# Reordering of the last experts' tensor-engine work, filler matmuls in the final expert, and an earlier gain multiply in the output tail

A Trainium2 kernel in Tile, reviewed for correctness before it was run.

## The reference

~~~python
import math
import jax, jax.numpy as jnp
from jax import lax
import numpy as np
D_MODEL = 1024
BATCH = 1
SEQ = 256
DEPTH = 1
GRID_W = 64
CTX_LEN = 256
D_MIX = D_MODEL
D_FOURIER = D_MIX // 4
FOURIER_GROUPS = 4
D_FG = D_FOURIER // FOURIER_GROUPS
HEAD_DIM = 64
NA_HEADS = (D_MIX // 2) // HEAD_DIM
D_NA = NA_HEADS * HEAD_DIM
D_CONV = D_MIX - D_FOURIER - D_NA
CONV_WIDTH = 3
D_IN_PROJ = D_FOURIER + 3 * D_NA + 3 * D_CONV
NA_KH = 8
NA_KW = 16
NA_QB = 16
NA_KB = 32
N_GROUPS = 4
EXPERTS_PER_GROUP = 8
N_EXPERTS = N_GROUPS * EXPERTS_PER_GROUP
TOP_K = 2
D_EXPERT = 512
EPS = 1e-6
NEG_INF = -1e30
kernel_name = "hybrid_fourier_natten_shortconv_hmoe_dit"
def rms_norm(x, gain):
    xf = x.astype(jnp.float32)
    y = xf * lax.rsqrt(jnp.mean(xf * xf, axis=-1, keepdims=True) + EPS)
    return (y * gain.astype(jnp.float32)).astype(x.dtype)
def split_in(u):
    o = [D_FOURIER, D_FOURIER + D_NA, D_FOURIER + 2 * D_NA, D_FOURIER + 3 * D_NA,
         D_FOURIER + 3 * D_NA + D_CONV, D_FOURIER + 3 * D_NA + 2 * D_CONV]
    f, q, k, v, gb, gc, h = jnp.split(u, o, axis=-1)
    heads = lambda t: t.reshape(*t.shape[:-1], NA_HEADS, HEAD_DIM)
    return f, heads(q), heads(k), heads(v), gb, gc, h
def fourier_mix(f):
    b, n, _ = f.shape
    fg = f.reshape(b, n, FOURIER_GROUPS, D_FG).astype(jnp.float32)
    out = jnp.fft.fft2(fg, axes=(1, 3), norm="ortho").real
    return out.reshape(b, n, D_FOURIER).astype(f.dtype)
def short_conv(h, w):
    return lax.conv_general_dilated(
        h, w[:, None, :].astype(h.dtype), window_strides=(1,), padding=((1, 1),),
        dimension_numbers=("NWC", "WIO", "NWC"), feature_group_count=h.shape[-1])
def na_latent(q, k, v, kc, vc, rpb):
    b, n, h, dh = q.shape
    rows = n // GRID_W
    kh = min(NA_KH, rows)
    ncb = GRID_W // NA_QB
    r = jnp.arange(rows)
    row_start = jnp.clip(r - kh // 2, 0, rows - kh)
    row_idx = row_start[:, None] + jnp.arange(kh)[None, :]
    cols = jnp.arange(GRID_W)
    col_start = jnp.clip(cols - NA_KW // 2, 0, GRID_W - NA_KW)
    band_start = jnp.clip(col_start[::NA_QB], 0, GRID_W - NA_KB)
    band_idx = band_start[:, None] + jnp.arange(NA_KB)[None, :]
    qcol = cols.reshape(ncb, NA_QB)
    qcs = col_start.reshape(ncb, NA_QB)
    kcol = band_idx[:, None, :]
    valid = (kcol >= qcs[..., None]) & (kcol < qcs[..., None] + NA_KW)
    roff = row_idx - r[:, None] + (NA_KH - 1)
    coff = jnp.clip(kcol - qcol[..., None] + (NA_KW - 1), 0, 2 * NA_KW - 2)
    bias = rpb[:, roff[:, None, None, :, None], coff[None, :, :, None, :]]
    qg = q.reshape(b, rows, ncb, NA_QB, h, dh)
    kg = k.reshape(b, rows, GRID_W, h, dh)
    vg = v.reshape(b, rows, GRID_W, h, dh)
    ri = row_idx[:, :, None, None]
    ci = band_idx[None, None]
    kb = kg[:, ri, ci]
    vb = vg[:, ri, ci]
    s_loc = jnp.einsum("brcqhd,brkcjhd->bhrcqkj", qg, kb).astype(jnp.float32)
    s_loc = jnp.where(valid[:, :, None, :], s_loc + bias.astype(jnp.float32), NEG_INF)
    s_ctx = jnp.einsum("brcqhd,blhd->bhrcql", qg, kc).astype(jnp.float32)
    kj = kh * NA_KB
    s = jnp.concatenate([s_loc.reshape(*s_loc.shape[:5], kj), s_ctx], axis=-1)
    p = jax.nn.softmax(s, axis=-1).astype(v.dtype)
    p_loc = p[..., :kj].reshape(s_loc.shape)
    p_ctx = p[..., kj:]
    o = (jnp.einsum("bhrcqkj,brkcjhd->brcqhd", p_loc, vb)
         + jnp.einsum("bhrcql,blhd->brcqhd", p_ctx, vc))
    return o.reshape(b, n, h * dh)
def na_context(qc, kc, vc):
    s = jnp.einsum("blhd,bmhd->bhlm", qc, kc).astype(jnp.float32)
    p = jax.nn.softmax(s, axis=-1).astype(vc.dtype)
    o = jnp.einsum("bhlm,bmhd->blhd", p, vc)
    return o.reshape(*o.shape[:2], D_NA)
def mix_out(f, attn, conv, w_fourier, w_out):
    return jnp.concatenate([fourier_mix(f) @ w_fourier, attn, conv], axis=-1) @ w_out
def hier_moe(t, w_rg, b_rg, w_re, b_re, w_gate, w_up, w_down):
    n_tok = t.shape[0]
    g_logits = (t @ w_rg + b_rg).astype(jnp.float32)
    g_prob = jax.nn.softmax(g_logits, axis=-1)
    g_idx = jnp.argmax(g_logits, axis=-1)
    g_w = jnp.take_along_axis(g_prob, g_idx[:, None], axis=-1)
    e_logits = (t @ w_re + b_re).astype(jnp.float32).reshape(n_tok, N_GROUPS, EXPERTS_PER_GROUP)
    e_sel = jnp.take_along_axis(e_logits, g_idx[:, None, None], axis=1)[:, 0]
    top_v, top_i = lax.top_k(e_sel, TOP_K)
    pair_w = g_w * jax.nn.softmax(top_v, axis=-1)
    expert_id = g_idx[:, None] * EXPERTS_PER_GROUP + top_i
    combine = jnp.sum(jax.nn.one_hot(expert_id, N_EXPERTS, dtype=jnp.float32)
                      * pair_w[..., None], axis=1).astype(t.dtype)
    y = jnp.zeros_like(t)
    for e in range(N_EXPERTS):
        he = jax.nn.silu(t @ w_gate[e]) * (t @ w_up[e])
        y = y + combine[:, e:e + 1] * (he @ w_down[e])
    return y
def trunk_layer(x, xc, mod_x, mod_c, norm1, norm2, w_in, w_fourier, w_conv, rpb, w_out,
                w_rg, b_rg, w_re, b_re, w_gate, w_up, w_down, last):
    b, n, d = x.shape
    l = xc.shape[1]
    sh1, sc1, g1, sh2, sc2, g2 = jnp.split(mod_x[:, None, :], 6, axis=-1)
    csh1, csc1, cg1, csh2, csc2, cg2 = jnp.split(mod_c, 6, axis=-1)
    scale = 1.0 / math.sqrt(HEAD_DIM)
    ux = (rms_norm(x, norm1) * (1 + sc1) + sh1) @ w_in
    uc = (rms_norm(xc, norm1) * (1 + csc1) + csh1) @ w_in
    fx, qx, kx, vx, bx, cx, hx = split_in(ux)
    fc, qc, kc, vc, bc, cc, hc = split_in(uc)
    attn_x = na_latent(qx * scale, kx, vx, kc, vc, rpb)
    conv_x = bx * short_conv(cx * hx, w_conv)
    x = x + g1 * mix_out(fx, attn_x, conv_x, w_fourier, w_out)
    if not last:
        attn_c = na_context(qc * scale, kc, vc)
        conv_c = bc * short_conv(cc * hc, w_conv)
        xc = xc + cg1 * mix_out(fc, attn_c, conv_c, w_fourier, w_out)
    hx2 = rms_norm(x, norm2) * (1 + sc2) + sh2
    if last:
        y = hier_moe(hx2.reshape(-1, d), w_rg, b_rg, w_re, b_re, w_gate, w_up, w_down)
        x = x + g2 * y.reshape(b, n, d)
    else:
        hc2 = rms_norm(xc, norm2) * (1 + csc2) + csh2
        tok = jnp.concatenate([hx2.reshape(-1, d), hc2.reshape(-1, d)], axis=0)
        y = hier_moe(tok, w_rg, b_rg, w_re, b_re, w_gate, w_up, w_down)
        x = x + g2 * y[:b * n].reshape(b, n, d)
        xc = xc + cg2 * y[b * n:].reshape(b, l, d)
    return x, xc
def setup_inputs(seed: int = 0) -> dict:
    key = jax.random.key(seed)
    ks = jax.random.split(key, 24)
    d = D_MODEL
    nrm = lambda k, shape, s: jax.random.normal(k, shape, jnp.float32) * s
    return {
        "x": nrm(ks[0], (BATCH, SEQ, d), 1.0),
        "c": nrm(ks[1], (BATCH, d), 1.0),
        "ctx": nrm(ks[2], (BATCH, CTX_LEN, d), 1.0),
        "c_ctx": nrm(ks[3], (d,), 1.0),
        "w_ada": nrm(ks[4], (DEPTH, d, 6 * d), 0.5 * d ** -0.5),
        "b_ada": nrm(ks[5], (DEPTH, 6 * d), 0.02),
        "norm1": 1.0 + nrm(ks[6], (DEPTH, d), 0.05),
        "norm2": 1.0 + nrm(ks[7], (DEPTH, d), 0.05),
        "w_in": nrm(ks[8], (DEPTH, d, D_IN_PROJ), d ** -0.5),
        "w_fourier": nrm(ks[9], (DEPTH, D_FOURIER, D_FOURIER), D_FOURIER ** -0.5),
        "w_conv": nrm(ks[10], (DEPTH, CONV_WIDTH, D_CONV), CONV_WIDTH ** -0.5),
        "rpb": nrm(ks[11], (DEPTH, NA_HEADS, 2 * NA_KH - 1, 2 * NA_KW - 1), 0.1),
        "w_out": nrm(ks[12], (DEPTH, D_MIX, d), D_MIX ** -0.5),
        "w_rg": nrm(ks[13], (DEPTH, d, N_GROUPS), d ** -0.5),
        "b_rg": nrm(ks[14], (DEPTH, N_GROUPS), 0.01),
        "w_re": nrm(ks[15], (DEPTH, d, N_EXPERTS), d ** -0.5),
        "b_re": nrm(ks[16], (DEPTH, N_EXPERTS), 0.01),
        "w_gate": nrm(ks[17], (DEPTH, N_EXPERTS, d, D_EXPERT), d ** -0.5),
        "w_up": nrm(ks[18], (DEPTH, N_EXPERTS, d, D_EXPERT), d ** -0.5),
        "w_down": nrm(ks[19], (DEPTH, N_EXPERTS, D_EXPERT, d), D_EXPERT ** -0.5),
        "norm_final": 1.0 + nrm(ks[20], (d,), 0.05),
    }
def reference(x, c, ctx, c_ctx, w_ada, b_ada, norm1, norm2, w_in, w_fourier, w_conv, rpb,
              w_out, w_rg, b_rg, w_re, b_re, w_gate, w_up, w_down, norm_final):
    xc = ctx
    sc = jax.nn.silu(c)
    scc = jax.nn.silu(c_ctx)
    for li in range(DEPTH):
        mod_x = sc @ w_ada[li] + b_ada[li]
        mod_c = scc @ w_ada[li] + b_ada[li]
        x, xc = trunk_layer(x, xc, mod_x, mod_c, norm1[li], norm2[li], w_in[li], w_fourier[li],
                            w_conv[li], rpb[li], w_out[li], w_rg[li], b_rg[li], w_re[li],
                            b_re[li], w_gate[li], w_up[li], w_down[li], li == DEPTH - 1)
    return rms_norm(x, norm_final)
_drawn_inputs = setup_inputs
def setup_inputs(seed=0):
    import zlib
    import numpy as np
    out = dict(_drawn_inputs(seed))
    spreads = {}
    factors = {'norm2': 2.891, 'rpb': 8.0, 'b_rg': 8.0, 'b_re': 5.854}
    for name, (base, spread) in spreads.items():
        noise = np.random.default_rng([zlib.crc32(name.encode()), seed]).standard_normal(out[name].shape)
        drawn = base * np.exp(spread * noise) if base else spread * noise
        out[name] = __import__('jax').numpy.asarray(drawn.astype(out[name].dtype))
    for name, factor in factors.items():
        out[name] = (out[name] * factor).astype(out[name].dtype)
    return out
~~~

## The kernel before

This version passed the check below.

Parts that the change does not touch are left out, as marked.

~~~python
import math
from contextlib import ExitStack
from functools import partial
from itertools import product
import numpy as np
import concourse.bass as bass
import concourse.tile as tile
from concourse import mybir
from concourse.masks import make_identity
from concourse._compat import with_exitstack
F32 = mybir.dt.float32
F32R = mybir.dt.float32r
BF16 = mybir.dt.bfloat16
I32 = mybir.dt.int32
U32 = mybir.dt.uint32
AF = mybir.ActivationFunctionType
OP = mybir.AluOpType
AX = mybir.AxisListType
PSUM = bass.MemoryType.PSUM
P = 128
D = 1024
SEQ = 256
NJ = D // P
HEADS = 8
DH = 64
GW = 64
ROWS = SEQ // GW
KW = 16
NG, EPG = 4, 8
NE = NG * EPG
DE = 512
CAP = 32
EPS = 1e-6
NEG = -1e30
OFF = 1000.0
PIECES = ((0, 0, 256), (1, 0, 256), (2, 0, 256), (3, 0, 128), (3, 128, 256))
NSLAB = 10
MIX = (0, 1, 6, 7, 2, 3, 4, 5)
ORDER = (0, 1, 4, 2, 3, 5, 6, 7)
CA = {}
# ... lines 41 to 45 left out
CA_W = _n
CB = {}
# ... lines 48 to 51 left out
CB_W = _n
STEPS = """
# ... lines 54 to 67 left out
def tile_kernel(ctx: ExitStack, tc: tile.TileContext, x, cx, small_a, small_b, b_g1, b_g2, w_ada, w_in, w_out, w_gu, w_dn, out):
    nc = tc.nc
    PE, DVE, ACT, POOL, SP = nc.tensor, nc.vector, nc.scalar, nc.gpsimd, nc.sync
    ctx.enter_context(tc.manual_schedule())
    keep = ctx.enter_context(tc.tile_pool(name="keep", bufs=1, side="left"))
    slabs = ctx.enter_context(tc.tile_pool(name="slabs", bufs=1, side="left"))
    pro = ctx.enter_context(ExitStack())
    pp = pro.enter_context(tc.tile_pool(name="pre", bufs=1, side="right"))
    ps = pro.enter_context(tc.tile_pool(name="ps", bufs=1, space=PSUM))
    def blk(i, n=P):
        return slice(i * n, (i + 1) * n)
    live = set()
    more = []
    def take(name, dt=F32):
        if more and more[-1] is None:
            more[-1] = name
            return more[0].tile([P, 4096], dt, name=name, tag="slab", bufs=1)
        assert len(live) < NSLAB, sorted(live)
        live.add(name)
        return slabs.tile([P, 4096], dt, name=name, tag="slab", bufs=NSLAB)
    def hold(name, dt=F32):
        t = take(name, dt)
        POOL.tensor_copy(t[:, 0:1], zero)
        return t
    queue = []
    for c in range(4):
# ... lines 94 to 97 left out
    queue += [("g2", 0, b_g2)] + [("ada2", t, w_ada[8 + t]) for t in range(2, 4)]
    for e in range(NE):
        queue += [("gu0", e, w_gu[e, 0]), ("gu1", e, w_gu[e, 1]), ("dn", e, w_dn[e])]
    queue.reverse()
    loaded = {}
    def pump():
        while queue:
# ... lines 105 to 107 left out
            if not (kind in ("ctx", "g2") or name in live):
                if NSLAB == len(live) and (not more or more[-1]):
                    return
                loaded[kind, i] = take(name)
            queue.pop()
# ... lines 113 to 119 left out
            elif kind == "g2":
                SP.dma_start(rg[0:P:32, :], src)
            elif kind == "dn" and i == NE - 1:
                v = [w.rearrange("p (q k f) -> p q k f", q=4, k=4) for w in (loaded[kind, i], src)]
                for q, a, b in PIECES:
                    SP.dma_start(v[0][:, q, :, a:b], v[1][:, q, :, a:b])
            elif kind == "gu1" and i == NE - 1:
                v = [w.rearrange("p (s j f) -> p s j f", s=2, j=4) for w in (loaded[kind, i], src)]
                for j in range(4):
# ... lines 129 to 137 left out
    xs = keep.tile([P, 2, D], F32, name="xs")
    sa = keep.tile([P, CA_W], F32, name="sa")
    rg = sa[:, 0:256]
    SP.dma_start(sa, small_a)
    for t in range(2):
        SP.dma_start(xs[:, t, :], x[blk(t), :])
    slab_c = take("c")
    cs = slab_c[:, 0:2048].rearrange("p (t f) -> p t f", t=2)
# ... lines 146 to 162 left out
    acc = pp.tile([P, 2048], F32, name="acc")
    pump()
    ident = keep.tile([P, P], F32, name="ident")
    make_identity(nc, ident)
    ones = keep.tile([P, P], F32, name="ones")
    DVE.memset(ones, 1.0)
    onesb = keep.tile([P, P], BF16, name="onesb")
    DVE.memset(onesb, 1.0)
    cst = keep.tile([P, 8], F32, name="cst")
# ... lines 172 to 177 left out
    iota_e = keep.tile([P, NE], F32, name="iota_e")
    POOL.iota(iota_e, pattern=[[1, NE]], base=0, channel_multiplier=0, allow_small_or_imprecise_dtypes=True)
    iota_r = keep.tile([P, CAP], F32, name="iota_r")
    POOL.tensor_scalar(iota_r, iota_e[:, 0:CAP], -OFF, None, op0=OP.add)
    trib = keep.tile([P, P], BF16, name="trib")
# ... lines 183 to 186 left out
    def normalise(src):
        for s in range(2):
            st = pp.tile([P, 2], F32, name="st", bufs=2)
# ... lines 190 to 192 left out
    def transposed():
        for s in range(2):
            for h in range(2):
                pt = ps.tile([P, 4, P], F32, name="b", tag="b", bufs=8)
                for j in range(4):
                    PE.transpose(pt[:, j, :], xnb[s][:, blk(4 * h + j)], ident)
                (ACT.copy if h else DVE.tensor_copy)(ut[:, 4 * h:4 * h + 4, s * P:(s + 1) * P], pt)
    ACT.activation(sct[:, :, 0], sa[:, CA["c"]], AF.Silu)
    ACT.activation(sct[:, :, 1], sa[:, CA["cc"]], AF.Silu)
    scx = keep.tile([P, NJ], F32, name="scx")
    DVE.tensor_copy(scx, sct[:, :, 0])
    step = {}
    def at(name):
        def put(f):
            step[name] = f
            return f
        return put
    def each(form, *ranges):
        def put(f):
            for k in product(*ranges):
                step[form.format(*k)] = partial(f, *k)
            return f
        return put
    held = {}
    def bank(shape=(P, 512), key=None):
        b = ps.tile(list(shape), F32, name="b", tag="b", bufs=8)
        if key is not None:
            held[key] = b
        return b
    g8 = slab_a[0:96, 3328:3392].bitcast(BF16)
    rpb3 = slab_a[0:96, 3392:3420].bitcast(BF16)
# ... lines 224 to 240 left out
    def _(g):
        pb = bank((64, 8, 64), ("band", g))
        for i in range(8):
            ck = 8 * g + i
            PE.matmul(pb[:, i, 0:56], g8[:, 63 - ck:127 - ck], rpb3, start=True, stop=True)
    def banded(rl, g):
        src = held["band", g][:, :, 0:56].rearrange("p c (h r) -> p h r c", r=7)
        mk = sa[64 * rl:64 * rl + 64, CA["mask"]][:, 8 * g:8 * g + 8]
        DVE.tensor_tensor(bt[64 * rl:64 * rl + 64, :, :, 8 * g:8 * g + 8], src[:, :, 1 - rl:7 - rl, :],
                          mk[:, None, None, :].to_broadcast([64, HEADS, 6, 8]), OP.add)
    each("Ba{}", range(8))(partial(banded, 0))
    each("B{}", range(8))(partial(banded, 1))
    m1 = slab_a[:, 3504:3536].rearrange("p (s k j) -> p s k j", s=2, k=2)
    b1 = sa[:, CA["b1"]].rearrange("p (k j) -> p k j", k=2)
# ... lines 255 to 267 left out
    def columns(key, r, n):
        pt = bank((P, n // P, P), key)
        for cb in range(n // P):
            PE.transpose(pt[:, cb, :], r[:, cb * P:(cb + 1) * P], ident)
    def column(key):
        return held[key].rearrange("p c (q r) -> p r q c", q=4)
    @each("fc{}", range(4))
    def _(c):
# ... lines 276 to 282 left out
    def tokens(s):
        return slice(s * SEQ, (s + 1) * SEQ)
    @each("U{}{}", range(2), range(4))
    def _(s, c):
# ... lines 287 to 310 left out
    def _(k):
        for h in range(2):
            pt = bank((P, 4, P), ("ctx", k, h))
            for j in range(4):
                PE.transpose(pt[:, j, :], xnb[k][:, blk(4 * h + j)], ident)
        if k:
            drop("c")
# ... lines 318 to 340 left out
    def sum_rows(key, a, bias=False):
        pa = bank((P, 256), key)
        for q in range(4):
            if bias:
                r = slice(32 * (q // 2), 32 * (q // 2) + 1)
                PE.matmul(pa[blk(q, 32), :], ones[r, 0:32], bq[r, blk(q % 2, 256)], start=True, stop=False)
            PE.matmul(pa[blk(q, 32), :], ones[:, 0:32], a[:, blk(q, 256)], start=not bias, stop=True)
    def area():
        f = loaded["small", 0]
        return {"dft": f[:, CB["dft"]].rearrange("p (t f) -> p t f", t=2), "bd": f[:, CB["bd"]].rearrange("p (s f) -> p s f", s=2),
                "wf": f[:, CB["wf"]].rearrange("p (m f) -> p m f", m=2), "w12": f[:, 1280:2304].rearrange("p (s m f) -> p s m f", s=2, m=2),
                "at": f[:, 512:1024].rearrange("p (m f) -> p m f", m=2), "vo": f[:, 1024:1280].rearrange("p (m f) -> p m f", m=2),
                "rg1": f[:, 2048:2304], "acc2": f[:, 2304:3328], "r2": f[:, 3328:3584], "yf": f[:, 3584:4096].rearrange("p (m f) -> p m f", m=2),
                "pt2": [f[:, blk(i, 1024)].rearrange("p (k n) -> p k n", k=4) for i in range(2)]}
    sh2 = keep.tile([P, 1, NJ], F32, name="sh2")
    a2 = keep.tile([P, 1, NJ], F32, name="a2")
    g1b, junk = acc[:, 0:D], acc[:, D:2 * D]
    wr = sa[:, CA["wr"]].rearrange("p (j f) -> p j f", j=NJ)
    lb = keep.tile([P, 40], F32, name="lb")
    step["ss1"] = lambda: sum_rows("ss1", acc[:, 0:D], True)
    step["rs1"] = lambda: ACT.copy(area()["rg1"], held["ss1"])
    step["ssh"] = lambda: sum_rows("ssh", acc[:, D:2 * D])
# ... lines 363 to 380 left out
    step["lba"] = lambda: DVE.tensor_tensor(sa[0:1, CA["br"]], sa[0:1, CA["br"]], held["lb"][0:1, :], OP.add)
    step["lc"] = lambda: PE.matmul(bank((P, 40), "lc"), ones[0:1, :], sa[0:1, CA["br"]], start=True, stop=True)
    step["lcd"] = lambda: DVE.tensor_copy(lb, held["lc"])
    @at("g3")
# ... lines 385 to 396 left out
    def _(q):
        PE.matmul(bank((P, 256), ("sp", q)), ones[32 * q:32 * q + 1, :], area()["rg1"][32 * q:32 * q + 1, :], start=True, stop=True)
    @each("sq1{}", range(4))
    def _(q):
        ACT.copy(g1b[:, blk(q, 256)], held["sp", q])
    TERMS = ((0, 0), (0, 1), (1, 0))
# ... lines 403 to 405 left out
    def _(n):
        kind, i, c = chunks[n]
        ws = split[n] = pp.tile([P, 2, 1024], F32R, name="ws", tag="ws", bufs=3)
# ... lines 409 to 435 left out
    XT, CT, ALL = slice(0, SEQ), slice(SEQ, 2 * SEQ), slice(0, 512)
    @each("fg{}", range(4))
    def _(c):
        if c == 0:
            bank((P, 2, SEQ), "pf"), bank((P, 2, SEQ), "pg")
        project(0, c, [[(held["pf"][:, t, :], XT, blk(t), False) for t in range(2)], [(held["pg"][:, m, :], blk(2 + m), XT, True) for m in range(2)]])
    def keys(c):
        project(1, c, [[(held["pk", m], blk(m), ALL, True)] for m in range(4)])
    def keys0(which):
        if which == 0:
            for m in range(4):
                bank((P, 512), ("pk", m))
        project(1, 0, [[(held["pk", m][:, s], blk(m), s, True) for s in (XT, CT)] for m in range(4)], which)
    each("k{}", range(1, 4))(keys)
    step["kx0"], step["k0"] = partial(keys0, 0), partial(keys0, 1)
    step["ft"] = lambda: DVE.tensor_copy(ft, held["pf"])
    step["gb"] = lambda: ACT.copy(gbt, held["pg"])
# ... lines 453 to 470 left out
    def pairs(i, key, c):
        if c == 0:
            for k in range(2):
                bank((P, 2, SEQ), (key, k))
        project(i, c, [[(held[key, k][:, m, :], blk(2 * k + m), XT, True) for m in range(2)] for k in range(2)])
    each("q{}", range(4))(partial(pairs, 2, "pq"))
    each("c{}", range(4))(partial(pairs, 4, "pc"))
    step["qt0"] = lambda: ACT.copy(qt[:, 0:2, :], held["pq", 0])
    step["qt1"] = lambda: DVE.tensor_copy(qt[:, 2:4, :], held["pq", 1])
# ... lines 480 to 486 left out
    def _(s):
        pj = bank((P, 2, 256), ("ch", s))
        for m in range(2):
            PE.matmul(pj[:, m, :], area()["bd"][:, s, :], area()["wf"][:, m, :], start=True, stop=True)
    @each("w1{}", range(2))
    def _(s):
# ... lines 493 to 512 left out
    def _(o):
        y, v, pj = area()["yf"][:, o, :], area()["vo"][:, o, 0:127], held["fo", o]
        DVE.tensor_tensor(y[:, od], pj[:, 127:0:-1], v[:, ::-1], OP.subtract)
        DVE.tensor_tensor(y[:, 1:128], pj[:, 1:128], v, OP.add)
    each("mf{}", range(2))(lambda o: mixed(True, o, area()["yf"][:, o, :]))
    each("ml{}", range(2))(lambda o: mixed(False, o, area()["yf"][:, o, :]))
    wc = sa[:, CA["conv"]]
# ... lines 520 to 525 left out
    def _(m):
# ... lines 527 to 530 left out
        DVE.tensor_tensor(z, z, gbt[:, m, :], OP.mult)
    each("cm{}", range(2))(lambda m: mixed(True, 6 + m, ct[:, m, :]))
    each("cl{}", range(2))(lambda m: mixed(False, 6 + m, ct[:, m, :]))
    pb = [[acc[:, blk(2 * i + hh, 512)] for hh in range(2)] for i in range(2)]
    mxs = pp.tile([P, 8, 4], F32, name="mx")
    @each("s{}", range(8))
    def _(u):
        m, t = divmod(u, 2)
        for hh in range(2):
            o = DH * hh
            PE.matmul(bank(key=("s", u, hh)), qt[o:o + DH, m, blk(t)], held["kt"][o:o + DH, m, :], start=True, stop=True)
    @each("X{}", range(8))
    def _(u):
# ... lines 544 to 565 left out
    def _(u):
        for hh in range(2):
            pt = bank((P, 4, P), ("t", u, hh))
            for k in range(4):
                PE.transpose(pt[:, k, :], pb[u % 2][hh][:, blk(k)], ident)
    each("y{}_", range(8))(lambda u: DVE.tensor_copy(area()["pt2"][0][:, :, blk(u % 2)], held["t", u, 0]))
    each("z{}_", range(8))(lambda u: ACT.copy(area()["pt2"][1][:, :, blk(u % 2)], held["t", u, 1]))
    @each("p{}", range(4))
    def _(m):
        po = bank((P, SEQ), ("p", m))
        for k in range(4):
            for hh in range(2):
                PE.matmul(po[blk(hh, DH), :], held["vt"][:, k, blk(2 * m + hh, DH)], area()["pt2"][hh][:, k, :], start=(k == 0), stop=(k == 3))
    each("ph{}", range(4))(lambda m: mixed(True, 2 + m, held["p", m]))
    each("pl{}", range(4))(lambda m: mixed(False, 2 + m, held["p", m]))
    @each("m{}t{}{}", range(NJ), range(2), range(2))
# ... lines 582 to 589 left out
    def freed(*names):
        drop(*names)
        pump()
    step["dg"], step["da"] = partial(freed, "g"), partial(freed, "a")
    step["duh"], step["dkv"] = partial(freed, "uh", "ul"), partial(freed, "kv")
    step["df"], step["dcat"] = partial(freed, "f"), partial(freed, "cat")
    lg = keep.tile([P, 2, 8 + NE], F32, name="lg")
    gl, le = lg[:, :, 0:8], lg[:, :, 8:]
    ss = keep.tile([P, 4], F32, name="ss")
    mg = keep.tile([P, 2, 8], F32, name="mg")
    ig = keep.tile([P, 2, 8], U32, name="ig")
    sm = keep.tile([P, 2, 16], F32, name="sm")
    ng = keep.tile([P, 2, NG], F32, name="ng")
    me = keep.tile([P, 2, 8], F32, name="me")
    ie = keep.tile([P, 2, 8], U32, name="ie")
    oh = keep.tile([P, 2, 2, NE], F32, name="oh")
    msk = keep.tile([P, 2, NE], BF16, name="msk")
    cmb = keep.tile([P, 2, NE], F32, name="cmb")
    rk = keep.tile([P, 2, NE], F32, name="rk")
    step["tb"] = lambda: ACT.activation(rr, zero.to_broadcast([P, 2]), AF.Sqrt)
    @each("x{}{}", range(2), range(2))
    def _(t, h):
        hs = blk(h, 512)
        DVE.tensor_tensor(junk[:, hs], held["yo", t, h], g1b[:, hs], OP.mult)
        DVE.tensor_tensor(xs[:, t, hs], junk[:, hs], xs[:, t, hs], OP.add)
    @each("tx{}{}", range(2), range(2))
    def _(t, h):
        pt = bank((P, 4, P), ("tx", t, h))
        for j in range(4):
            PE.transpose(pt[:, j, :], xs[:, t, blk(4 * h + j)], ident)
    @each("sx{}{}", range(2), range(2))
    def _(t, h):
        ACT.activation(junk[:, blk(h, 512)], xs[:, t, blk(h, 512)], AF.Square, accum_out=ss[:, 2 * t + h:2 * t + h + 1])
    @each("cx{}{}", range(2), range(2))
    def _(t, h):
        if "x1t" not in held:
            held["x1t"] = pp.tile([P, NJ, SEQ], F32, name="x1t", tag="ws", bufs=3)
# ... lines 627 to 639 left out
    def route(t):
        lv = le[:, t, :].rearrange("p (g e) -> p g e", g=NG)
        return [lambda: DVE.scalar_tensor_tensor(lg[:, t, :], held["pl", t], rr[:, t:t + 1], lb, op0=OP.mult, op1=OP.add),
                lambda: DVE.max(mg[:, t, :], gl[:, t, :]),
                lambda: DVE.max_index(ig[:, t, :], mg[:, t, :], gl[:, t, :]),
# ... lines 645 to 647 left out
                lambda: DVE.max_index(ie[:, t, :], me[:, t, :], le[:, t, :]),
                lambda: DVE.tensor_tensor(oh[:, t], iota_e[:, None, :].to_broadcast([P, 2, NE]), ie[:, t, 0:2, None].to_broadcast([P, 2, NE]), OP.is_equal),
                lambda: DVE.tensor_tensor(msk[:, t, :], oh[:, t, 0, :], oh[:, t, 1, :], OP.add)]
    def run(names):
        for name in names.split():
            step[name]()
    run("g8 b0 b1 Ba0 B0 Ba1")
    normalise(xs)
    run("B1")
    transposed()
    run(STEPS)
    def onehot(g, st, *ts):
        for t in ts or (slice(0, 2),):
            r = rk[:, t, 4 * g:4 * g + 4]
            n = list(st[:, t].shape)
            DVE.tensor_tensor(st[:, t], r[..., None].to_broadcast(n), iota_r[:, None, :].to_broadcast(n) if len(n) == 3 else
                              iota_r[:, None, None, :].to_broadcast(n), OP.is_equal)
        return st
    fsr = keep.tile([P, 2, 4, CAP], F32, name="fsr")
    def place(t, p):
        return [lambda: DVE.scalar_tensor_tensor(rk[:, t, :], msk[:, t, :], -OFF, p, op0=OP.mult, op1=OP.add),
                lambda: onehot(0, fsr, t),
                lambda: DVE.tensor_scalar(fsr[:, t], fsr[:, t], rr[:, t:t + 1], None, op0=OP.mult)]
    routes = route(0), route(1)
    for fs in routes:
        fs.pop(0)()
    pro.close()
    ACT.activation(sm[:, :, 3], zero.to_broadcast([P, 2]), AF.Exp)
    over = keep.tile([P, 1], I32, name="over")
    ge = keep.tile([P, 2, NG], F32, name="ge")
    more += [ctx.enter_context(tc.tile_pool(name="more", bufs=1, side="right")), None]
    pump()
    mo = ctx.enter_context(tc.tile_pool(name="mo", bufs=1, side="right", reuse_waits="tile"))
    pm = ctx.enter_context(tc.tile_pool(name="pm", bufs=1, space=PSUM))
    def mbank(shape=(P, 512), tag="b"):
        return pm.tile(list(shape), F32, name="m", tag=tag, bufs={"b": 7, "f": 1}[tag])
    py = {}
    for a, b in ((0, 512), (512, 768), (768, 1024)):
        whole = mbank((P, 2, 256)) if a else None
        for t in range(2):
            py[t, a, b] = whole[:, t, :] if a else mbank()
            PE.matmul(py[t, a, b], ident, xs[:, t, a:b], start=(t == 0 or not a), stop=False)
    pr = mbank((P, 3, NE))
    for fs in zip(*routes):
        for f in fs:
            f()
    PE.matmul(pr[:, 0, :], trib, msk[:, 0, :], start=True, stop=True)
    for i, first_ in ((1, trib), (2, onesb)):
        PE.matmul(pr[:, i, :], onesb, msk[:, 0, :], start=True, stop=False)
        PE.matmul(pr[:, i, :], first_, msk[:, 1, :], start=False, stop=True)
    for fs in zip(place(0, pr[:, 0, :]), place(1, pr[:, 1, :])):
        for f in fs:
            f()
    DVE.tensor_reduce(most, pr[:, 2, :], axis=AX.X, op=OP.max)
# ... lines 702 to 707 left out
    def weights():
# ... lines 709 to 712 left out
        DVE.tensor_tensor(sm[:, :, 11:12], sm[:, :, 10:11], sm[:, :, 7:8], OP.mult)
        DVE.tensor_tensor(oh, oh, sm[:, :, 10:12, None].to_broadcast([P, 2, 2, NE]), OP.mult)
        DVE.tensor_tensor(cmb, oh[:, :, 0, :], oh[:, :, 1, :], OP.add)
    state = {}
    def group(g):
        st = fst if g == 0 else onehot(g, mo.tile([P, 2, 4, CAP], F32, name="st"))
        if g:
            DVE.tensor_tensor(fsr, st, rr[:, :, None, None].to_broadcast([P, 2, 4, CAP]), OP.mult)
        state[g] = [st, None, None]
    def weighted(g):
        sw = mo.tile([P, 2, 4, CAP], F32, name="sw", tag="sw")
        POOL.tensor_tensor(sw, state[g][0], cmb[:, :, 4 * g:4 * g + 4, None].to_broadcast([P, 2, 4, CAP]), OP.mult)
        return sw
    def turned(g, sw):
        pg = mbank((P, 2, P))
        for t in range(2):
            PE.transpose(pg[:, t, :], sw[:, t], ident)
        state[g][1] = mo.tile([P, 2, P], F32, name="sl", tag="sl")
        ACT.copy(state[g][1], pg)
        return pg
    def gathered(e):
        pg = mbank((P, 256))
        for t in range(2):
            for q in range(4):
                PE.matmul(pg[32 * q:32 * q + 32, :], fsr[:, t, e % 4, :], xs[:, t, blk(q, 256)], start=(t == 0), stop=(t == 1))
        gt = mo.tile([P, 256], F32, name="gt", tag="gt")
        (DVE.tensor_copy if e == 0 else ACT.copy)(gt, pg)
        return gt
    def placed(e, gt):
        pt = mbank((P, 2, 4, CAP))
        for c in range(2):
            PE.transpose(pt[:, c], gt[:, blk(c)], ident)
        dst = xg[:, e % 4].rearrange("p (q c) n -> p c q n", c=2)
        for v, op, src in ((a2, OP.mult, pt), (sh2, OP.add, dst)):
            w = v.rearrange("p o (q c) -> p (o c) q", c=2)[..., None].to_broadcast([P, 2, 4, CAP])
            DVE.tensor_tensor(dst, src, w, op)
    def scatter(g):
        _, sl, yg = state[g]
        for (t, a, b), p in py.items():
            PE.matmul(p, sl[:, t, :], yg[:, a:b], start=False, stop=False)
    def hidden(e, between={}):
        wgu = [loaded[f"gu{h}", e].rearrange("p (s j f) -> p s j f", s=2, j=4) for h in range(2)]
        pg = mbank((P, 2, P))
        for j in range(NJ):
            for q in range(4):
                PE.matmul(pg[32 * q:32 * q + 32], xg[:, e % 4, j, :], wgu[j // 4][:, :, j % 4, q * P:(q + 1) * P],
                          start=(j == 0), stop=(j == NJ - 1))
            if j % 4 == 3:
                drop(f"gu{j // 4}_{e}")
                pump()
            for f in between.get(j, ()):
                f()
        sg = mo.tile([P, P], F32, name="sg", tag="sg", bufs=2)
        ACT.activation(sg, pg[:, 0, :], AF.Silu)
        hh = mo.tile([P, P], F32, name="hh", bufs=2)
        DVE.tensor_tensor(hh, pg[:, 1, :], sg, OP.mult)
        for f in between.get(NJ, ()):
            f()
        pt = mbank((P, P))
        PE.transpose(pt, hh, ident)
        ht = mo.tile([P, P], F32, name="ht")
        DVE.tensor_copy(ht, pt)
        for f in between.get(NJ + 1, ()):
            f()
        return ht
    def project_down(e, ht, yg, i):
        wdn = loaded["dn", e].rearrange("p (q k f) -> p q k f", q=4, k=4)
        pd = mbank((P, 256))
        for k in range(4):
            for q in range(4):
                PE.matmul(pd[32 * q:32 * q + 32, :], ht[:, 32 * k:32 * k + 32], wdn[:, q, k, :], start=(k == 0), stop=(k == 3))
        drop(f"dn_{e}")
        pump()
        for q in range(4):
            rows = blk(q, 32)
            DVE.tensor_tensor(yg[blk(i, 32), blk(q, 256)], pd[rows, :], g2q[rows, :], OP.mult)
    def upto(e):
        got = {}
        def fetch():
            got["gt"] = gathered(e + 1)
        def put():
            placed(e + 1, got["gt"])
        if e in (15, NE - 1):
            return hidden(e)
        return hidden(e, {NJ: [fetch], NJ + 1: [put]})
    def expert(e):
        g, i = divmod(e, 4)
        ht = upto(e)
        if i == 2 and g < NE // 4 - 1:
            group(g + 1)
        if i == 0:
            if g not in (0, 4):
                scatter(g - 1)
            state[g][2] = mo.tile([P, D], F32, name="yg", tag="yg")
        project_down(e, ht, state[g][2], i)
        if i == 1:
            state[g][1] = weighted(g)
        if i == 2:
            pg = turned(g, state[g][1])
            if e > NE - 4:
                for q in range(4):
                    (ACT.copy if q % 2 else DVE.tensor_copy)(sl1[blk(q, 32)], pg[blk(3, 32)])
    def gain_rows():
        for h in range(2):
            pb = mbank((P, 4, P))
            for j in range(4):
                PE.matmul(pb[:, j, :], sa[:, CA["nf"]][:, 4 * h + j:4 * h + j + 1].to_broadcast([P, P]), ident, start=True, stop=True)
            ACT.copy(nfb[:, blk(h, 512)], pb)
    def gate_rows():
        for q in range(4):
            pb = mbank((P, 256))
            PE.matmul(pb, ones[32 * q:32 * q + 1, :], rg[32 * q:32 * q + 1, :], start=True, stop=True)
            ACT.copy(g2b[:, blk(q, 256)], pb)
    def overflow():
        late = mo.tile([P, 2, NE], F32, name="late")
        DVE.scalar_tensor_tensor(late, rk, CAP - OFF - 0.5, cmb, op0=OP.is_gt, op1=OP.mult)
        for t in range(2):
            xt = mo.tile([P, D], F32, name="xt", tag="yg")
            DVE.tensor_scalar(xt, xs[:, t, :], rr[:, t:t + 1], None, op0=OP.mult)
            xf = mo.tile([P, NJ, P], F32, name="xf", tag="xg")
            for j in range(NJ):
                pt = mbank((P, P), "f")
                PE.transpose(pt, xt[:, blk(j)], ident)
                DVE.tensor_scalar(xf[:, j, :], pt, a2[:, 0, j:j + 1], sh2[:, 0, j:j + 1], op0=OP.mult, op1=OP.add)
            for e in range(NE):
                gu = w_gu[e].rearrange("h p (s j f) -> p h s j f", s=2, j=4)
                dn = w_dn[e].rearrange("p (q k f) -> p q k f", q=4, k=4)
                for k in range(4):
                    pg = mbank((P, 2, P), "f")
                    for s in range(2):
                        w = mo.tile([P, NJ, P], F32, name="fw", tag="yg")
                        for h in range(2):
                            POOL.dma_start(w[:, 4 * h:4 * h + 4, :], gu[:, h, s, :, blk(k)])
                        for j in range(NJ):
                            PE.matmul(pg[:, s, :], w[:, j, :], xf[:, j, :], start=(j == 0), stop=(j == NJ - 1))
                    sg = mo.tile([P, P], F32, name="fs", tag="sg", bufs=2)
                    ACT.activation(sg, pg[:, 0, :], AF.Silu)
                    DVE.tensor_tensor(sg, pg[:, 1, :], sg, OP.mult)
                    for q in range(4):
                        wd = mo.tile([P, 256], F32, name="fd", tag="sw")
                        POOL.dma_start(wd, dn[:, q, k, :])
                        pd = mbank((P, 256), "f")
                        PE.matmul(pd, sg, wd, start=True, stop=True)
                        y = mo.tile([P, 256], F32, name="fy", tag="sl")
                        DVE.tensor_scalar(y, pd, late[:, t, e:e + 1], None, op0=OP.mult)
                        pd = mbank((P, 256), "f")
                        PE.matmul(pd, ones[32 * q:32 * q + 1, :], rg[32 * q:32 * q + 1, :], start=True, stop=True)
                        DVE.tensor_tensor(y, y, pd, OP.mult)
                        p = py[(t, 0, 512) if q < 2 else (t, 256 * q, 256 * q + 256)]
                        PE.matmul(p[:, blk(q, 256)] if q < 2 else p, ident, y, start=False, stop=False)
    def tokens():
        return mo.tile([P, 4, NJ, CAP], F32, name="xg", tag="xg")
    fst = mo.tile([P, 2, 4, CAP], F32, name="st")
    xg = tokens()
    group(0)
    placed(0, gathered(0))
    g2q = mo.tile([P, 256], F32, name="g2q")
    pq = mbank((P, 256))
    for q in range(4):
        PE.matmul(pq[blk(q, 32), :], ones[32 * q:32 * q + 1, 0:32], rg[32 * q:32 * q + 1, :], start=True, stop=True)
    ACT.copy(g2q, pq)
    onehot(0, fst)
    weights()
    for e in range(NE - 4):
        expert(e)
        if e == 15:
            scatter(3)
            n_over = nc.values_load(over[0:1, 0:1], min_val=0, max_val=1)
            with tc.If(n_over > 0):
                overflow()
            xg = tokens()
            placed(e + 1, gathered(e + 1))
    g = NE // 4 - 1
    expert(NE - 4)
    fin = take("fin")
    g2b, nfb = fin[:, 0:D], fin[:, D:2 * D]
    junk, sl1 = fin[:, 2 * D:2 * D + 512], fin[:, 2 * D + 512:2 * D + 768].rearrange("p (t n) -> p t n", t=2)
    gate_rows()
    expert(NE - 3)
    gain_rows()
    expert(NE - 2)
    _, sl, yg = state[g]
    e = NE - 1
    fs = mo.tile([P, 8, 2], F32, name="fst")
    n = 3 * CAP
    def group_add(k):
        (t, a, b), p = list(py.items())[k]
        PE.matmul(p, sl[0:n, t, :], yg[0:n, a:b], start=False, stop=False)
    ht = hidden(e, {3: [partial(group_add, k) for k in (0, 1, 2)], 6: [partial(group_add, 3)], 7: [partial(group_add, k) for k in (4, 5)]})
    py = {(t, a): p for (t, a, b), p in py.items()}
    yg1 = mo.tile([P, D], F32, name="yg1", tag="yg")
    ACT.activation(fs[:, 7, :], zero.to_broadcast([P, 2]), AF.Sqrt)
    wdn = loaded["dn", e].rearrange("p (q k f) -> p q k f", q=4, k=4)
    def quarters(q, a, b):
        cs = slice(256 * q + a, 256 * q + b)
        pd = mbank((P, b - a))
        for k in range(4):
            PE.matmul(pd[blk(k, 32), :], ht[:, blk(k, 32)], wdn[:, q, k, a:b], start=True, stop=True)
        DVE.tensor_tensor(yg1[:, cs], pd, g2b[:, cs], OP.mult)
    def add(q, a, b):
        p0 = (0, 0, 512, 768)[q]
        cs = slice(256 * q + a, 256 * q + b)
        full = q > 0 and b == 256
        for t in range(2):
            PE.matmul(py[t, p0][:, cs.start - p0:cs.stop - p0], sl1[:, t, :], yg1[:, cs], start=False, stop=(full and (t == 1 or q < 2)))
    def squares(q):
        p0 = (0, 0, 512, 768)[q]
        cs = slice(p0, 256 * q + 256)
        for t in range(2):
            ACT.activation(junk[:, 0:cs.stop - p0], py[t, p0], AF.Square, accum_out=fs[:, q, t:t + 1])
    quarters(*PIECES[0])
    quarters(*PIECES[1])
    add(*PIECES[0])
    quarters(*PIECES[2])
    add(*PIECES[1])
    quarters(*PIECES[3])
    squares(1)
    add(*PIECES[2])
    quarters(*PIECES[4])
    squares(2)
    add(*PIECES[3])
    add(*PIECES[4])
    for t in range(2):
        DVE.tensor_tensor(xs[:, t, 0:512], py[t, 0], nfb[:, 0:512], OP.mult)
    DVE.tensor_tensor(fs[:, 4, :], fs[:, 1, :], fs[:, 2, :], OP.add)
    DVE.tensor_scalar(fs[:, 4, :], fs[:, 4, :], 1.0 / D, EPS, op0=OP.mult, op1=OP.add)
    squares(3)
    for t in range(2):
        ACT.activation(fs[:, 5, t:t + 1], fs[:, 3, t:t + 1], AF.Sqrt, bias=fs[:, 4, t:t + 1], scale=1.0 / D)
    DVE.reciprocal(fs[:, 6, :], fs[:, 5, :])
    drop(f"dn_{e}")
    a, b = 512, 768
    r = [fs[:, 6, t:t + 1] for t in range(2)]
    DVE.tensor_scalar(xs[:, 0, 0:a], xs[:, 0, 0:a], r[0], None, op0=OP.mult)
    SP.dma_start(out[blk(0), 0:a], xs[:, 0, 0:a])
    ACT.activation(xs[:, 1, 0:a], xs[:, 1, 0:a], AF.Copy, scale=r[1])
    ACT.dma_start(out[blk(1), 0:a], xs[:, 1, 0:a])
    for t in range(2):
        for c in (a, b):
            DVE.scalar_tensor_tensor(xs[:, t, c:c + 256], py[t, c], r[t], nfb[:, c:c + 256], op0=OP.mult, op1=OP.mult)
        SP.dma_start(out[blk(t), a:], xs[:, t, a:])
def _constants():
    n = np.arange(SEQ)
    th = 2.0 * np.pi * ((n[:, None] * n[None, :]) % SEQ) / SEQ
    dft = np.concatenate([np.cos(th)[:, 0:129], np.sin(th)[:, 1:128]], axis=1).reshape(2, P, 256).transpose(1, 0, 2).reshape(P, 512)
    m = np.arange(64)
    ph = 2.0 * np.pi * ((m[:, None] * m[None, :]) % 64) / 64
    scale = 1.0 / math.sqrt(SEQ * 64)
    bd = np.zeros((P, 2, P))
    for i in range(2):
        s = slice(64 * i, 64 * i + 64)
        bd[s, 0, s] = np.cos(ph) * scale
        bd[s, 1, s] = -np.sin(ph) * scale
    cols = np.arange(GW)
    start = np.clip(cols - KW // 2, 0, GW - KW)
    valid = (cols[None, :] >= start[:, None]) & (cols[None, :] < start[:, None] + KW)
    mask = np.tile(np.where(valid, 0.0, NEG), (2, 1))
    g8 = np.zeros((P, P))
    for i in range(3):
        for r in range(31):
            g8[32 * i + r, 78 - r] = 8.0
    f = np.float32
    return dft.astype(f), bd.reshape(P, 256).astype(f), mask.astype(f), g8.astype(f)
def _columns(v):
    return v.reshape(-1, P).T
def kernel(**inputs):
    import concourse.bacc as _bacc
    import concourse.tile as _tile
    from concourse import mybir as _mybir
    from concourse.bass_utils import run_bass_kernel_spmd as _run
    a = {k: np.ascontiguousarray(v) for k, v in inputs.items()}
    dft, bd, mask, g8 = _constants()
    wa = a["w_ada"][0]
    a0 = wa[:, 0:2048].reshape(NJ, P, 2, 4, 256).transpose(3, 1, 0, 2, 4).reshape(4, P, 4096)
    a1 = wa[:, 2048:4096].reshape(4, 2, P, 2048).transpose(0, 2, 1, 3).reshape(4, P, 4096)
    a2 = wa[:, 4096:6144].reshape(2, 4, P, 2, 1024).transpose(3, 0, 2, 1, 4).reshape(4, P, 4096)
    w_ada = np.concatenate([a0, a1, a2])
    wi = a["w_in"][0].reshape(NJ, P, 2560).transpose(1, 0, 2)
    groups = [np.r_[0:256, 1792:2048], np.r_[768:1280], np.r_[256:768], np.r_[1280:1792], np.r_[2048:2560]]
    w_in = np.stack([wi[:, :, g].reshape(P, 4096) for g in groups])
    w_out = a["w_out"][0].reshape(NJ, P, D)[list(MIX)].reshape(2, 4, P, D).transpose(0, 2, 1, 3).reshape(2, P, 4096)
    gu = np.stack([a["w_gate"][0].reshape(NE, 2, 4, P, DE), a["w_up"][0].reshape(NE, 2, 4, P, DE)], axis=2)
    w_gu = gu.transpose(0, 1, 4, 2, 3, 5).reshape(NE, 2, P, 4096)
    w_dn = a["w_down"][0].reshape(NE, 4, P, 4, 256).transpose(0, 2, 3, 1, 4).reshape(NE, P, 4096)
    sa = np.zeros((P, CA_W), np.float32)
    sa[:, CA["c"]] = _columns(a["c"][0])
# ... lines 999 to 1022 left out
    args = [nc.dram_tensor(f"in_{k}", v.shape, _mybir.dt.from_np(v.dtype), kind="ExternalInput").ap() for k, v in named.items()]
    args.append(nc.dram_tensor("out_y", (SEQ, D), F32, kind="ExternalOutput").ap())
    with _tile.TileContext(nc) as tc:
        tile_kernel(tc, *args)
    r = _run(nc, [{f"in_{k}": v for k, v in named.items()}], core_ids=[0])
    return r.results[0]["out_y"].reshape(1, SEQ, D)
~~~

## The change

The change aims to shorten the end of the kernel. It transposes each group's scatter weights before the third expert's down projection, and it builds the final-norm gain rows inside expert 30's hidden matmuls. It adds the first 96 rows of the last group before expert 31 starts, and puts small filler matmuls into expert 31 so the tensor engine stays busy while weights arrive. In the tail, columns 512 to 767 are multiplied by the gain before the reciprocal root is known, so only a per-token scale remains afterwards.

~~~diff
--- before.py
+++ after.py
@@ -785,34 +785,34 @@
         pump()
         for q in range(4):
             rows = blk(q, 32)
             DVE.tensor_tensor(yg[blk(i, 32), blk(q, 256)], pd[rows, :], g2q[rows, :], OP.mult)
-    def upto(e):
+    def upto(e, also={}):
         got = {}
         def fetch():
             got["gt"] = gathered(e + 1)
         def put():
             placed(e + 1, got["gt"])
         if e in (15, NE - 1):
             return hidden(e)
-        return hidden(e, {NJ: [fetch], NJ + 1: [put]})
-    def expert(e):
+        return hidden(e, {NJ: [fetch], NJ + 1: [put]} | also)
+    def expert(e, also={}):
         g, i = divmod(e, 4)
-        ht = upto(e)
+        ht = upto(e, also)
         if i == 2 and g < NE // 4 - 1:
             group(g + 1)
         if i == 0:
             if g not in (0, 4):
                 scatter(g - 1)
             state[g][2] = mo.tile([P, D], F32, name="yg", tag="yg")
-        project_down(e, ht, state[g][2], i)
-        if i == 1:
-            state[g][1] = weighted(g)
         if i == 2:
             pg = turned(g, state[g][1])
             if e > NE - 4:
                 for q in range(4):
                     (ACT.copy if q % 2 else DVE.tensor_copy)(sl1[blk(q, 32)], pg[blk(3, 32)])
+        project_down(e, ht, state[g][2], i)
+        if i == 1:
+            state[g][1] = weighted(g)
     def gain_rows():
         for h in range(2):
             pb = mbank((P, 4, P))
             for j in range(4):
@@ -888,18 +888,21 @@
     g2b, nfb = fin[:, 0:D], fin[:, D:2 * D]
     junk, sl1 = fin[:, 2 * D:2 * D + 512], fin[:, 2 * D + 512:2 * D + 768].rearrange("p (t n) -> p t n", t=2)
     gate_rows()
     expert(NE - 3)
-    gain_rows()
-    expert(NE - 2)
+    expert(NE - 2, {3: [gain_rows]})
     _, sl, yg = state[g]
     e = NE - 1
     fs = mo.tile([P, 8, 2], F32, name="fst")
     n = 3 * CAP
     def group_add(k):
         (t, a, b), p = list(py.items())[k]
         PE.matmul(p, sl[0:n, t, :], yg[0:n, a:b], start=False, stop=False)
-    ht = hidden(e, {3: [partial(group_add, k) for k in (0, 1, 2)], 6: [partial(group_add, 3)], 7: [partial(group_add, k) for k in (4, 5)]})
+    for k in range(6):
+        group_add(k)
+    def warm():
+        PE.matmul(mbank((P, 256), "f"), ident, g2q, start=True, stop=True)
+    ht = hidden(e, {4: [warm], 5: [warm], 6: [warm], NJ: [warm]})
     py = {(t, a): p for (t, a, b), p in py.items()}
     yg1 = mo.tile([P, D], F32, name="yg1", tag="yg")
     ACT.activation(fs[:, 7, :], zero.to_broadcast([P, 2]), AF.Sqrt)
     wdn = loaded["dn", e].rearrange("p (q k f) -> p q k f", q=4, k=4)
@@ -937,20 +940,22 @@
     DVE.tensor_tensor(fs[:, 4, :], fs[:, 1, :], fs[:, 2, :], OP.add)
     DVE.tensor_scalar(fs[:, 4, :], fs[:, 4, :], 1.0 / D, EPS, op0=OP.mult, op1=OP.add)
     squares(3)
     for t in range(2):
+        DVE.tensor_tensor(xs[:, t, 512:768], py[t, 512], nfb[:, 512:768], OP.mult)
+    for t in range(2):
         ACT.activation(fs[:, 5, t:t + 1], fs[:, 3, t:t + 1], AF.Sqrt, bias=fs[:, 4, t:t + 1], scale=1.0 / D)
     DVE.reciprocal(fs[:, 6, :], fs[:, 5, :])
     drop(f"dn_{e}")
+    r = [fs[:, 6, t:t + 1] for t in range(2)]
     a, b = 512, 768
-    r = [fs[:, 6, t:t + 1] for t in range(2)]
     DVE.tensor_scalar(xs[:, 0, 0:a], xs[:, 0, 0:a], r[0], None, op0=OP.mult)
     SP.dma_start(out[blk(0), 0:a], xs[:, 0, 0:a])
     ACT.activation(xs[:, 1, 0:a], xs[:, 1, 0:a], AF.Copy, scale=r[1])
     ACT.dma_start(out[blk(1), 0:a], xs[:, 1, 0:a])
     for t in range(2):
-        for c in (a, b):
-            DVE.scalar_tensor_tensor(xs[:, t, c:c + 256], py[t, c], r[t], nfb[:, c:c + 256], op0=OP.mult, op1=OP.mult)
+        DVE.scalar_tensor_tensor(xs[:, t, b:], py[t, b], r[t], nfb[:, b:], op0=OP.mult, op1=OP.mult)
+        DVE.tensor_scalar(xs[:, t, a:b], xs[:, t, a:b], r[t], None, op0=OP.mult)
         SP.dma_start(out[blk(t), a:], xs[:, t, a:])
 def _constants():
     n = np.arange(SEQ)
     th = 2.0 * np.pi * ((n[:, None] * n[None, :]) % SEQ) / SEQ
~~~

## The check

The check is the build for the chip, then a run in the instruction-level simulator with its race detector on. The run must end, and the outputs must be finite and agree with the reference within bounds. The ways it can end:

A. it passes
B. a data race: two accesses to the same memory (SBUF, PSUM or DRAM) that nothing orders, a PSUM bank conflict among them
C. a semaphore race: a wait that different increments can meet, or an increment or clear that is not ordered with a wait and can change what the wait sees
D. deadlock or hang: instructions wait on each other for ever, whether the build finds the cycle, the simulator stops, or the run times out
E. NaN or inf turns up in an output or on the way
F. wrong values: finite, but they differ from the reference by more than the check allows
G. a read of memory that was never written or still holds another tile's data, or an access out of bounds
H. the build refuses the kernel: no space, an operand or instruction that the hardware rules do not allow, or a check of the builder such as low-precision accumulation
I. the chip stops the program with an error

## The review, before the run

**PSUM slots, tag "b" (7 banks).** `py` holds four: two full banks for columns 0 to 511, and two `whole` tiles. Three rotate.
- In `hidden(30)` at j = 3, `pg` is open and `gain_rows` takes two more, so exactly 7 are live.
- Each `pb` is emptied by `ACT.copy(nfb[:, blk(h, 512)], pb)`, which depends only on matmuls already issued.
- The next request is `gathered(31)` at NJ. By then the silu and the `hh` product that read `pg` are already issued, as are both `pb` copies. Whichever slot it takes, the wait points backwards in every queue, so there is no cycle.
- The `start=True` matmuls of `gain_rows` land in other banks than the open `pg` group. By the Trainium skill's PSUM page, a start flag clears written-bits only within its own bank and quadrants, so `pg` keeps accumulating.

**Tag "f" (1 bank).** This is the place that deserves the least trust. Until now only `overflow()` used it, inside the `If` at e = 15. `warm` now allocates it four times outside.
- The four tiles have one accessor each, a PE write, so each reuse is PE after PE in program order.
- The last readers inside the `If` are DVE operations from expert 15. PE has waited on later DVE work many times since, for instance on `ht` in every expert.
- The result is never read, so no value depends on it.
- Operands are `ident` [128,128] and `g2q` [128,256], both F32. All four 32-row blocks of `g2q` are written through `pq`. Its tag is its own and nothing reuses it.

**`turned` before `project_down`.**
- Its input is `state[g][1]`, the `sw` tile from `weighted` at i = 1 of the previous expert, so it already exists.
- Slot "sl" has one buffer. The previous `sl` is last read by `scatter(g - 1)` at i = 0, or by `scatter(3)` after expert 15. Both precede the new `ACT.copy`.
- `group(g + 1)` still precedes `turned`. It rewrites `st` and `fsr`, not `sw`.
- For e = 30 the four `sl1` copies read `pg[blk(3, 32)]` before `pd` is requested.

**`group_add` before `hidden(31)`.**
- It reads `sl[0:96]` and `yg[0:96]`. Experts 28, 29 and 30 fill exactly rows 0 to 95, the last in `project_down(30)`, and the tile dependency makes PE wait on that DVE write.
- Rows 96 to 127 are not read.
- `py` still has its three-part keys here, because the rebinding follows `hidden`. All six entries are added once.
- `yg1` takes the single "yg" slot only after these reads.

**Tail.**
- `xs[:, t, 512:768]` is overwritten after its last reader, `gathered(31)`, and the overlap is tracked.
- `py[t, 512]` is complete: `add(*PIECES[2])` precedes it, with stop on t = 1. `squares(2)` reads the same tile and Tile orders the two.
- `squares(3)` uses the other `whole` bank, so the new DVE reads do not collide with it.
- The product has one PSUM input, and all shapes are [128,256].
- `nfb` was completely written during expert 30.
- Afterwards, columns 768 to 1023 get `py * r * nfb`, and columns 512 to 767 get the saved product times `r[t]`. Every column is scaled once by each factor.
- The DMA of `xs[:, t, a:]` follows both writes. `r`, `a` and `b` are defined before use.

**Control.** The dict union leaves keys NJ and NJ + 1 intact, since `also` holds only key 3. Expert 15 ignores `also` but is called with the default. The order of `drop` and `pump` calls is unchanged, so slab allocation and weight DMAs are as before.

**Numerics.** Only the rounding of one product order changes. The accumulation order within each `py` bank stays the same.

Chances: A 92%, B 2%, C 1%, D 2%, E 0.5%, F 1%, G 0.5%, H 1%, I 0%.

Forecast: A

## The result

The version passed the check. It also gave the right result on a Trainium2 chip.

## Which parts matter

Each of these was run through the same check:

- the change without its part at lines 892 to 901 (from `gain_rows()`) of the kernel before: passed the check

## Why

The version passed the check and gave the right result on a Trainium2 chip. The reasons below come from the code. The slips described were not run.

**Gain rows inside expert 30.** `py` holds four banks of tag "b": two from `mbank()` and two `whole` tiles. Seven buffers leave three to rotate. At j = 3 of `hidden(30)`, `pg` is open and `gain_rows` takes two more, one per h. The room is just enough, and each `pb` is emptied at once by `ACT.copy(nfb[:, blk(h, 512)], pb)`. The next request is `gathered(31)` at key NJ. It comes after the silu and the `hh` product that read `pg`, so the last reader of each of the three rotating tiles stands earlier in code than the waiter. Had `gain_rows` held three tiles open before its first copy, the third would have waited for a slot whose release stood later in code.

The `start=True` matmuls of `gain_rows` do not hurt the open `pg` sum. They write other banks, and the Trainium skill's page "PSUM — Partial Sum Buffer" limits the clearing of written-bits to the bank and quadrants written.

**Early transposes.** `turned` reads the `sw` tile that `weighted` made in the trip with i = 1, one expert earlier. The single "sl" buffer was last read by `scatter(6)` in expert 28 before expert 30 refills it. Running `turned` at its new place in the i = 1 trip, before `weighted`, would have handed it `None`.

**Early group additions.** Experts 28, 29 and 30 fill rows 0 to 95 of `yg`, and `group_add` reads `yg[0:n, a:b]` with n = 96. The loop stands after `expert(NE - 2)`, so `project_down(30)` precedes it. It stands before `py` loses its three-part keys and before `yg1` takes the one "yg" slot. Using 128 rows would have read rows of `yg` that nothing had written. Calling it after the rebinding would have failed to unpack the keys. The six additions keep their old order, so the sums in `py` keep theirs.

**Filler matmuls.** `warm` writes the one "f" bank with `start=True`, and nothing reads it. No value depends on it, and each of its four tiles has one accessor, a PE write, in program order. Its operands `ident` and `g2q` are written long before.

**Tail.** The new multiply reads `py[t, 512]` on DVE. It follows `DVE.tensor_tensor(fs[:, 4, :], fs[:, 1, :], fs[:, 2, :], OP.add)` in the same queue, and that add needs the output of `squares(2)`, the ACT reader of the same bank. `squares(3)` reads another bank. The last PE write to `py[t, 512]` is in `add(*PIECES[2])`, before `squares(2)`. The saved product is scaled once by `DVE.tensor_scalar(xs[:, t, a:b], xs[:, t, a:b], r[t], None, op0=OP.mult)` before the DMA. Without that line these columns would leave unnormalised.

**Evidence.** With the part from `gain_rows()` at lines 892 to 901 left out, the rest also passed. The moved `turned` and the tail therefore do not lean on the new placement of the gain rows, additions and fillers. The reverse was not run.

It is not settled whether the `overflow()` branch was taken, so reuse of the "f" bank after a taken branch rests on reading alone. No run shows any gain in time.

## On a chip

The check counts a PSUM bank conflict as a data race, and none was reported; the Trainium skill's PSUM page says a collision on a chip raises an error status and can leave wrong data. Here the stated chip run gave the right result, which covers the path its inputs took. Nothing shown says whether the filler matmuls kept the tensor engine's clock up.

## The review in hindsight

The forecast of A was right. The deciding step was the bank count, "exactly 7 are live", together with the remark that by `gathered(31)` the readers of `pg` and both `pb` copies are already issued. That rules out a slot cycle at that request. The check of rows 0 to 95 and of the three-part `py` keys closed two other likely faults.

One step was right and can be backed further. For `py[t, 512]` the review said "Tile orders the two". The code gives a second reason: the add into `fs[:, 4, :]` makes DVE wait for the output of `squares(2)` before the new multiply can start.

For the "f" bank, it argued the case where the branch runs and did not treat the case where it is skipped. In the skipped case no tile of tag "f" comes earlier on that path, and the bank's earlier users are tiles of the closed pool `ps`, which spanned all 8 banks. This gap did not affect the forecast.

## What to carry to other kernels

When work is moved into a loop body that already holds PSUM tiles under `tc.manual_schedule()`, count the long-lived tiles, the open one and the new ones against the tag's buffers, and check that at each new request some slot of the tag is unused or has its last access earlier in code than the request. When an accumulation is moved earlier, check that every row it reads is already written and that the names it uses are not yet rebound. When a product is split around a late scale, check that each column meets each factor once before its DMA.
